# A change to a kernel

A Trainium2 kernel in Tile for eight cores. Each change is traced through the code before it is run; then its result is given, and at the end why.

## The reference

~~~python
import jax, jax.numpy as jnp
from jax import lax
import numpy as np
D_MODEL = 2048
BATCH = 1
SEQ = 2048
DEPTH = 1
D_MIX = D_MODEL
W_POOL = D_MIX // 2
W_LRU = D_MIX - W_POOL
POOL_WINDOWS = (2, 4, 8, 16)
N_POOL_GROUPS = len(POOL_WINDOWS)
POOL_GROUP = W_POOL // N_POOL_GROUPS
N_LRU_HEADS = 4
LRU_HEAD = W_LRU // N_LRU_HEADS
N_DIR = 2
CONV_WIDTH = 4
LRU_C = 8.0
EPS = 1e-6
kernel_name = "bidir_hybrid_pool_rglru_block"
def rms_norm(x, g):
    xf = x.astype(jnp.float32)
    y = xf * lax.rsqrt(jnp.mean(xf * xf, axis=-1, keepdims=True) + EPS)
    return (y * g.astype(jnp.float32)).astype(x.dtype)
def pool_mixer(u, w_pool, b_pool, pool_scale):
    B, S, _ = u.shape
    uf = u.astype(jnp.float32)
    cs = jnp.concatenate([jnp.zeros((B, 1, W_POOL), jnp.float32), jnp.cumsum(uf, axis=1)], axis=1)
    t = jnp.arange(S)
    outs = []
    for g, w in enumerate(POOL_WINDOWS):
        lo = w // 2
        hi = w - lo - 1
        start = jnp.maximum(t - lo, 0)
        end = jnp.minimum(t + hi, S - 1) + 1
        csg = cs[..., g * POOL_GROUP:(g + 1) * POOL_GROUP]
        total = csg[:, end, :] - csg[:, start, :]
        cnt = (end - start).astype(jnp.float32)[None, :, None]
        outs.append(total / cnt - uf[..., g * POOL_GROUP:(g + 1) * POOL_GROUP])
    pooled = jnp.stack(outs, axis=2).astype(u.dtype)
    mixed = jnp.einsum('bsgp,gpq->bsgq', pooled, w_pool) + b_pool
    return mixed.reshape(B, S, W_POOL) * pool_scale
def centred_dwconv(u, conv_w, conv_b):
    S = u.shape[1]
    left = CONV_WIDTH // 2
    up = jnp.pad(u, ((0, 0), (left, CONV_WIDTH - left - 1), (0, 0)))
    out = conv_b
    for k in range(CONV_WIDTH):
        out = out + up[:, k:k + S, :] * conv_w[k]
    return out
def linear_scan(a, b, reverse):
    def combine(l, r):
        a_l, b_l = l
        a_r, b_r = r
        return a_l * a_r, a_r * b_l + b_r
    _, h = lax.associative_scan(combine, (a, b), axis=1, reverse=reverse)
    return h
def bidir_rg_lru(u, w_gate, b_gate, lru_lambda):
    B, S, _ = u.shape
    uh = u.reshape(B, S, N_LRU_HEADS, LRU_HEAD)
    gates = jnp.einsum('bshc,nhce->nbshe', uh, w_gate) + b_gate[:, None, None]
    gates = jax.nn.sigmoid(gates.astype(jnp.float32))
    r = gates[..., :LRU_HEAD].reshape(N_DIR, B, S, W_LRU)
    i = gates[..., LRU_HEAD:].reshape(N_DIR, B, S, W_LRU)
    log_a = -LRU_C * r * jax.nn.softplus(-lru_lambda.astype(jnp.float32))[:, None, None, :]
    a = jnp.exp(log_a)
    mult = jnp.sqrt(-jnp.expm1(2.0 * log_a))
    bx = mult * i * u.astype(jnp.float32)[None]
    h_f = linear_scan(a[0], bx[0], reverse=False)
    h_b = linear_scan(a[1], bx[1], reverse=True)
    return (h_f + h_b).astype(u.dtype)
def setup_float32(seed: int = 0) -> dict:
    key = jax.random.key(0)
    ks = jax.random.split(key, 24)
    f32 = jnp.float32
    nrm = lambda k, shape, s: jax.random.normal(k, shape, f32) * s
    a0 = jax.random.uniform(ks[14], (DEPTH, N_DIR, W_LRU), f32, 0.9, 0.999)
    p = a0 ** (1.0 / LRU_C)
    lru_lambda = jnp.log(p) - jnp.log1p(-p)
    return {
        "x": nrm(ks[0], (BATCH, SEQ, D_MODEL), 1.0),
        "c": nrm(ks[1], (BATCH, D_MODEL), 1.0),
        "norm_g": 1.0 + nrm(ks[2], (DEPTH, D_MODEL), 0.02),
        "w_ada": nrm(ks[3], (DEPTH, D_MODEL, 3 * D_MODEL), 0.5 * D_MODEL ** -0.5),
        "b_ada": nrm(ks[4], (DEPTH, 3 * D_MODEL), 0.02),
        "w_in": nrm(ks[5], (DEPTH, D_MODEL, 2 * D_MIX), D_MODEL ** -0.5),
        "b_in": nrm(ks[6], (DEPTH, 2 * D_MIX), 0.02),
        "w_pool": nrm(ks[7], (DEPTH, N_POOL_GROUPS, POOL_GROUP, POOL_GROUP), POOL_GROUP ** -0.5),
        "b_pool": nrm(ks[8], (DEPTH, N_POOL_GROUPS, POOL_GROUP), 0.02),
        "pool_scale": 1.0 + nrm(ks[9], (DEPTH, W_POOL), 0.1),
        "conv_w": nrm(ks[10], (DEPTH, CONV_WIDTH, W_LRU), CONV_WIDTH ** -0.5),
        "conv_b": nrm(ks[11], (DEPTH, W_LRU), 0.02),
        "w_gate": nrm(ks[12], (DEPTH, N_DIR, N_LRU_HEADS, LRU_HEAD, 2 * LRU_HEAD), LRU_HEAD ** -0.5),
        "b_gate": nrm(ks[13], (DEPTH, N_DIR, N_LRU_HEADS, 2 * LRU_HEAD), 0.02),
        "lru_lambda": lru_lambda,
        "out_norm_pool_g": 1.0 + nrm(ks[15], (DEPTH, W_POOL), 0.02),
        "out_norm_lru_g": 1.0 + nrm(ks[16], (DEPTH, W_LRU), 0.02),
        "w_out": nrm(ks[17], (DEPTH, D_MIX, D_MODEL), D_MIX ** -0.5),
        "b_out": nrm(ks[18], (DEPTH, D_MODEL), 0.02),
        "final_norm_g": 1.0 + nrm(ks[19], (D_MODEL,), 0.02),
    }
def reference_float32(x, c, norm_g, w_ada, b_ada, w_in, b_in, w_pool, b_pool, pool_scale,
              conv_w, conv_b, w_gate, b_gate, lru_lambda, out_norm_pool_g, out_norm_lru_g,
              w_out, b_out, final_norm_g):
    c_act = jax.nn.silu(c)
    for l in range(DEPTH):
        mod = c_act @ w_ada[l] + b_ada[l]
        shift, scale, gate = jnp.split(mod, 3, axis=-1)
        h = rms_norm(x, norm_g[l]) * (1.0 + scale[:, None, :]) + shift[:, None, :]
        z = h @ w_in[l] + b_in[l]
        u_pool = z[..., :W_POOL]
        u_lru = z[..., W_POOL:D_MIX]
        g_pool = z[..., D_MIX:D_MIX + W_POOL]
        g_lru = z[..., D_MIX + W_POOL:]
        y_pool = pool_mixer(u_pool, w_pool[l], b_pool[l], pool_scale[l])
        y_lru = bidir_rg_lru(centred_dwconv(u_lru, conv_w[l], conv_b[l]),
                             w_gate[l], b_gate[l], lru_lambda[l])
        y_pool = rms_norm(y_pool, out_norm_pool_g[l]) * jax.nn.silu(g_pool)
        y_lru = rms_norm(y_lru, out_norm_lru_g[l]) * jax.nn.silu(g_lru)
        y = jnp.concatenate([y_pool, y_lru], axis=-1) @ w_out[l] + b_out[l]
        x = x + gate[:, None, :] * y
    return rms_norm(x, final_norm_g)
_first_inputs = setup_float32
def setup_float32(seed=0):
    import zlib
    import numpy as np
    out = dict(_first_inputs(seed))
    spreads = {}
    factors = {'norm_g': 8.0,
     'b_ada': 3.384,
     'b_in': 5.438,
     'b_pool': 30.42,
     'pool_scale': 4.119,
     'conv_b': 6.436,
     'b_gate': 27.218,
     'out_norm_pool_g': 32.709,
     'out_norm_lru_g': 31.162,
     'b_out': 64.0,
     'final_norm_g': 8.544}
    for name, (base, spread) in spreads.items():
        noise = np.random.default_rng([zlib.crc32(name.encode()), seed]).standard_normal(out[name].shape)
        drawn = base * np.exp(spread * noise) if base else spread * noise
        out[name] = __import__('jax').numpy.asarray(drawn.astype(out[name].dtype))
    for name, factor in factors.items():
        out[name] = (out[name] * factor).astype(out[name].dtype)
    return out
_narrow_inputs = setup_float32
def setup_float32(seed=0):
    out = dict(_narrow_inputs(seed))
    wider = {'out_norm_pool_g': 4.48, 'out_norm_lru_g': 4.48, 'b_out': 9.2, 'final_norm_g': 3.3}
    for name, times in wider.items():
        mean = out[name].mean()
        out[name] = (mean + times * (out[name] - mean)).astype(out[name].dtype)
    return out
_drawn_inputs = setup_float32
def setup_float32(seed=0):
    import zlib
    import numpy as np
    out = dict(_drawn_inputs(seed))
    spreads = {}
    factors = {}
    for name, (base, spread) in spreads.items():
        noise = np.random.default_rng([zlib.crc32(name.encode()), seed]).standard_normal(out[name].shape)
        drawn = base * np.exp(spread * noise) if base else spread * noise
        out[name] = __import__('jax').numpy.asarray(drawn.astype(out[name].dtype))
    for name, factor in factors.items():
        out[name] = (out[name] * factor).astype(out[name].dtype)
    return out
def setup_inputs():
    return {k: jnp.asarray(v).astype(jnp.bfloat16) for k, v in setup_float32(0).items()}
def reference(**inputs):
    out = reference_float32(**{k: v.astype(jnp.float32) for k, v in inputs.items()})
    return jax.tree.map(lambda v: v.astype(jnp.bfloat16), out)
~~~

## The kernel

This version passes the check below. Parts that the changes do not touch are left out, as marked.

~~~python
import numpy as np
import ml_dtypes
from concourse import mybir, bass
from concourse.replica_groups import get_dma_mask_from_physical, logical_to_physical_core_id
from concourse.libnrt import PhysicalAddress
Q = ("core_b", "hbm")
AF = mybir.ActivationFunctionType
ALU = mybir.AluOpType
AX = mybir.AxisListType
BF = mybir.dt.bfloat16
F32 = mybir.dt.float32
NB = 416
def input_shard_spec():
    return {
# ... lines 15 to 17 left out
        "conv_w": (None, None, Q),
        "conv_b": (None, Q),
# ... lines 20 to 23 left out
        "b_gate": (None, None, Q, None),
        "lru_lambda": (None, None, Q),
    }
def band_tables():
    S = 2048
    tab = np.zeros((8, 128, NB), np.float32)
    for pid in range(8):
# ... lines 31 to 33 left out
        def coef(s, t):
            a, b = max(t - lo, 0), min(t + hi, S - 1)
            v = 1.0 / (b - a + 1) if a <= s <= b else 0.0
            return v - (1.0 if s == t else 0.0)
        base = th * 1024
        for slot, j in ((0, 0), (1, 3), (2, 7)):
            for d in range(128):
                t = base + j * 128 + d
                for s in range(max(0, d - 16), min(128, d + 17)):
                    tab[pid, s, slot * 128 + d] = coef(base + j * 128 + s, t)
        for d in range(8):
            t = base + 3 * 128 + d
            for s in range(112, 128):
                tab[pid, s, 384 + d] = coef(base + 2 * 128 + s, t)
            t = base + 3 * 128 + 120 + d
            for s in range(16):
                tab[pid, s, 392 + d] = coef(base + 4 * 128 + s, t)
        if th == 1:
            for d in range(8):
                for s in range(8):
                    tab[pid, s, 400 + d] = coef(base - 8 + s, base + d)
        else:
            for d in range(8):
                for s in range(8):
                    tab[pid, 8 + s, 408 + d] = coef(base + 1024 + s, base + 1016 + d)
    return tab.astype(ml_dtypes.bfloat16)
def mask_tables():
    m = np.zeros((8, 128, 34), np.float32)
    for pid in range(8):
        th, q = pid // 4, pid % 4
        m[pid, :, 0] = 1.0 if th == 1 else 0.0
        m[pid, :, 1] = 1.0 if th == 0 else 0.0
        part = (1 - th) * 4 + q
        v = np.zeros((8, 4), np.float32)
        if th == 1:
            v[part, 0:2] = 1.0
        else:
            v[part, 2:4] = 1.0
        m[pid, :, 2:] = v.reshape(-1)[None, :]
    return m
def kernel(tc, ins, outs):
    nc = tc.nc
    V, A, P, T, S = nc.vector, nc.scalar, nc.gpsimd, nc.tensor, nc.sync
    G8 = [list(range(8))]
    out = outs[0]
    x, w_in, w_ada = ins["x"], ins["w_in"], ins["w_ada"]
    ident_d = nc.inline_tensor(np.eye(128, dtype=ml_dtypes.bfloat16), name="ident_d")
    band_d = nc.inline_tensor(band_tables(), name="band_d")
    mask_d = nc.inline_tensor(mask_tables(), name="mask_d")
    pS = S.partition_id()
    thS, qS = pS // 4, pS & 3
    pP = P.partition_id()
    qP = pP & 3
    with tc.sbuf_pool(name="main", bufs=1) as mp, tc.psum_pool(name="psum", bufs=8) as pp:
        used = [0]
        def at(name, shape, dt, off=None):
            n = int(np.prod(shape[1:])) * (4 if dt == F32 else 2)
            if off is None:
                off = used[0]
                used[0] = off + (n + 31) // 32 * 32
            return mp.tile(shape, dt, name=name, offset=off)
        def psum(shape=(128, 512), dt=F32):
            return pp.tile(list(shape), dt, name="ps", tag="ps")
        big = at("big", [128, 16448], F32)
        RECV = big[:].rearrange("p (j r f) -> p j r f", j=8, r=8)
        hT = big[:, 0:8192].bitcast(BF).rearrange("p (k t) -> p k t", k=16)
        w_u = big[:, 8192:12288].bitcast(BF).rearrange("p (k t) -> p k t", k=16)
        w_g = big[:, 12288:16384].bitcast(BF).rearrange("p (k t) -> p k t", k=16)
        a_all = big[:, 8192:12288].rearrange("p (k t) -> p k t", k=4)
        B0 = used[0]
        xt = [at("x%d" % j, [128, 2048], BF) for j in range(8)]
        trs = [at("tr%d" % j, [128, 1024], F32, off=B0 + j * 4096) for j in range(2)]
        tis = [at("ti%d" % j, [128, 1024], BF, off=B0 + 8192 + j * 2048) for j in range(2)]
        a2s = [at("a2%d" % j, [128, 1024], BF, off=B0 + 12288 + j * 2048) for j in range(2)]
        tns = [at("tn%d" % j, [128, 1024], BF, off=B0 + 16384 + j * 2048) for j in range(2)]
        used[0] = B0
        YP = [at("YP%d" % h, [128, 4, 516], F32) for h in range(2)]
        YL = [at("YL%d" % h, [128, 4, 516], F32) for h in range(2)]
        C0 = used[0]
        wada_s = at("wada_s", [128, 16, 512], BF)
        wada_g = at("wada_g", [128, 16, 512], BF, off=C0)
        bx = at("bx", [128, 4, 1024], BF, off=C0)
        vv = at("vv", [128, 4, 1024], BF, off=C0 + 8192)
        hh = at("hh", [128, 4, 1024], BF, off=C0 + 8192)
        D0 = used[0]
        w_o = at("w_o", [128, 16, 512], BF)
        xs = [at("xs%d" % j, [128, 2048], BF, off=D0 + j * 4096) for j in range(2)]
        sqj = at("sqj", [128, 2048], BF, off=D0 + 8192)
        xh = at("xh", [16, 2048], BF, off=D0 + 12288)
        wgate = at("wgate", [128, 2, 2, 512], BF)
        wpool = at("wpool", [128, 2, 256], BF)
        ident = at("ident", [128, 128], BF)
# ... lines 126 to 137 stand in the diff
        MOD = at("MOD", [128, 8, 4], F32)
        gs = at("gs", [128, 16], F32)
        shc = at("shc", [128, 16], BF)
        car = at("car", [128, 4], F32)
        CAR = at("CAR", [128, 8, 4], F32)
        cm = at("cm", [128, 8, 4], F32)
        ci = at("ci", [128, 4], F32)
        hv = at("hv", [128, 48], F32)
        bU = at("bU", [128, 2], F32)
        bG = at("bG", [128, 4], F32)
        hG = at("hG", [128, 4], F32)
        kk = at("kk", [128, 24], F32)
        ssx = [at("ssx%d" % j, [128, 1], F32) for j in range(9)]
        rx = [at("rx%d" % j, [128, 1], F32) for j in range(9)]
        mh = at("mh", [128, 16], F32)
        rr = [at("rr%d" % j, [128, 4], F32) for j in range(4)]
        rq = [at("rq%d" % j, [128, 4], F32) for j in range(4)]
        gcol = at("gcol", [128, 4], F32)
        ghi = at("ghi", [128, 4], BF)
        glo = at("glo", [128, 4], F32)
        gate_bc = at("gate_bc", [128, 512], F32)
        gb_bc = at("gb_bc", [128, 512], F32)
        fg_bc = at("fg_bc", [128, 512], BF)
        bo_bc = at("bo_bc", [128, 512], BF)
        hTh = at("hTh", [128, 16, 16], BF)
        U0 = used[0]
        ulru = at("ulru", [128, 2, 1032], BF)
        uc = at("uc", [128, 2, 1024], BF)
        upool = at("upool", [128, 8, 256], BF)
        y2p = at("y2p", [128, 2, 1024], BF, off=used[0] - 4096)
        uhalo = at("uhalo", [16, 256], BF)
        uht = at("uht", [128, 2, 16], BF)
        pooled = at("pooled", [128, 2, 1024], BF)
        yl = at("yl", [128, 2, 1024], BF, off=used[0] - 4096)
        yp = at("yp", [128, 2, 1024], BF)
        y2l = at("y2l", [128, 2, 1024], BF, off=used[0] - 4096)
        payP = [at("payP%d" % h, [128, 516], F32) for h in range(2)]
        payL = [at("payL%d" % h, [128, 516], F32) for h in range(2)]
        zts = [at("zt%d" % h, [128, 512], BF) for h in range(3)]
        yzs = [at("yz%d" % h, [128, 512], BF) for h in range(3)]
        caccs = [at("cacc%d" % h, [128, 256], F32) for h in range(4)]
        dg = at("dg", [128, 8, 128], BF)
        O0 = U0
        t1s = [at("t1_%d" % i, [128, 512], F32, off=O0 + i * 2048) for i in range(2)]
        xbs = [at("xb_%d" % i, [128, 512], F32, off=O0 + 4096 + i * 2048) for i in range(2)]
        xos = [at("xo_%d" % i, [128, 512], BF, off=O0 + 8192 + i * 1024) for i in range(2)]
        pays = [at("po_%d" % i, [128, 257], F32, off=O0 + 8192 + 2048 + i * 1056) for i in range(2)]
# ... lines 185 to 211 stand in the diff
        def ld_win(dst, c0, off, halves=2):
            for h in range(halves):
                k = 16 // halves
                S.dma_start(
                    out=dst[:, h * k:(h + 1) * k, c0:c0 + 256],
                    in_=w_in[0, h * k * 128:(h + 1) * k * 128, bass.ds(qS * 256 + off, 256)].rearrange("(k p) n -> p k n", p=128),
                )
        def ld_x(j):
            S.dma_start(out=xt[j][:], in_=x[0, bass.ds(thS * 1024 + j * 128, 128), :])
# ... lines 221 to 226 stand in the diff
        S.dma_start(out=xh[8:16, :], in_=x[0, bass.ds(thS * 1016 + 1024, 8), :])
        for j in range(4, 8):
            ld_x(j)
        S.dma_start(out=wgate[:, 0], in_=ins["w_gate"][0, 0, 0].rearrange("(k p) e -> p k e", p=128))
        S.dma_start(out=wgate[:, 1], in_=ins["w_gate"][0, 1, 0].rearrange("(k p) e -> p k e", p=128))
        ld_win(w_u, 256, 0)
        S.dma_start(out=wpool[:], in_=ins["w_pool"][0, 0].rearrange("(k p) e -> p k e", p=128))
        ld_win(w_g, 0, 2048)
        ld_win(w_g, 256, 3072)
        V.memset(mh[:], -0.5)
# ... lines 237 to 255 stand in the diff
        def rstd(j, src, rows, dst):
            A.activation(sqj[0:rows, :], src, AF.Square, accum_out=ssx[j][0:rows, :])
            V.tensor_scalar(ssx[j][0:rows, :], ssx[j][0:rows, :], 1.0 / 2048, 1e-6, op0=ALU.mult, op1=ALU.add)
            P.tensor_tensor(rx[j][0:rows, :], ssx[j][0:rows, :], mh[0:rows, 0:1], op=ALU.pow)
            V.tensor_scalar(dst, src, rx[j][0:rows, :], None, op0=ALU.mult)
        def x_chunk(ch):
            for jj in range(2):
                rstd(ch * 2 + jj, xt[ch * 2 + jj][:], 128, xs[jj][:])
            for K4 in range(4):
                pt = psum((128, 4, 256), BF)
                for jj in range(2):
                    for k in range(4):
                        K = K4 * 4 + k
                        T.transpose(pt[:, k, jj * 128:(jj + 1) * 128], xs[jj][:, K * 128:(K + 1) * 128], ident[:])
                o = hT[:, K4 * 4:K4 * 4 + 4, ch * 256:(ch + 1) * 256]
                if K4 == 1:
                    A.activation(o, pt[:], AF.Copy)
                else:
                    V.tensor_copy(o, pt[:])
        def u_lru_cols(src, c0, n):
            pu = psum()
            for m in range(2):
                for K in range(16):
                    T.matmul(pu[:, m * n:(m + 1) * n], lhsT=w_u[:, K, m * 128:(m + 1) * 128], rhs=src[:, K, c0:c0 + n], start=(K == 0), stop=(K == 15))
            return pu
        def conv(ch):
            a = ch * 256 - 1 if ch else 0
            b = ch * 256 + 255 if ch < 3 else 1024
            for m in range(2):
                ca = caccs[(ch * 2 + m) % 4][:, 0:b - a] if b - a <= 256 else None
                if ca is None:
                    ca = cacc_l[:, 0:b - a]
                V.tensor_scalar(ca, ulru[:, m, a:b], hv[:, 12 + m:13 + m], hv[:, 10 + m:11 + m], op0=ALU.mult, op1=ALU.add)
                for k in range(1, 4):
# ... lines 290 to 299 stand in the diff
                T.matmul(psb[:, m:m + 1], lhsT=w_u[:, K, m * 128:(m + 1) * 128], rhs=shc[:, K:K + 1], start=(K == 0), stop=(K == 15))
        for K in range(16):
            wk = w_u[:, K, 0:256]
            if K % 3 == 2:
                A.activation(wk, wk, AF.Copy, scale=gs[:, K:K + 1])
# ... lines 305 to 313 stand in the diff
        V.tensor_tensor(kk[:, 4:8], lam, kk[:, 0:4], op=ALU.max)
        A.activation(kk[:, 8:12], kk[:, 4:8], AF.Exp, scale=-1.0)
        A.activation(kk[:, 8:12], kk[:, 8:12], AF.Ln, bias=1.0)
        V.tensor_scalar(kk[:, 0:4], kk[:, 0:4], 0.0, None, op0=ALU.max)
        V.tensor_tensor(kk[:, 8:12], kk[:, 8:12], kk[:, 0:4], op=ALU.add)
        V.tensor_scalar(kk[:, 12:16], kk[:, 8:12], -4.0, None, op0=ALU.mult)
        V.tensor_scalar(kk[:, 16:20], kk[:, 8:12], -8.0, None, op0=ALU.mult)
        V.tensor_scalar(kk[:, 20:24], kk[:, 8:12], 4.0, None, op0=ALU.mult)
        def scale_w(w, c0, n):
            for K4 in range(4):
                o = w[:, K4 * 4:K4 * 4 + 4, c0:c0 + n]
                P.tensor_tensor(o, o, gs[:, K4 * 4:K4 * 4 + 4].unsqueeze(2).to_broadcast([128, 4, n]), op=ALU.mult)
        for ch in range(4):
            pu = u_lru_cols(hT, ch * 256, 256)
            if ch < 3:
                x_chunk(ch + 1)
            for m in range(2):
                o = ulru[:, m, 2 + ch * 256: 2 + (ch + 1) * 256]
                if m == 0:
                    V.tensor_scalar(o, pu[:, 0:256], bU[:, 0:1], None, op0=ALU.add)
                else:
                    A.activation(o, pu[:, 256:512], AF.Identity, bias=bU[:, 1:2])
            if ch == 0:
                rstd(8, xh[:], 16, xh[:])
                ph = psum((128, 16, 16), BF)
                for K in range(16):
                    T.transpose(ph[:, K, :], xh[:, K * 128:(K + 1) * 128], ident[0:16, 0:16])
                V.tensor_copy(hTh[:], ph[:])
                pu = u_lru_cols(hTh, 0, 16)
                for m in range(2):
                    V.tensor_scalar(ulru[:, m, 0:2], pu[:, m * 16 + 6:m * 16 + 8], bU[:, m:m + 1], mask[:, 0:1], op0=ALU.add, op1=ALU.mult)
                    V.tensor_scalar(ulru[:, m, 1026:1027], pu[:, m * 16 + 8:m * 16 + 9], bU[:, m:m + 1], mask[:, 1:2], op0=ALU.add, op1=ALU.mult)
                scale_w(w_u, 256, 256)
            conv(ch)
        def gate_mm(d, e):
            res = []
            for hf in range(2):
                pg = psum()
                for K in range(2):
                    T.matmul(pg[:], lhsT=wgate[:, d, K, e * 128:(e + 1) * 128], rhs=uc[:, K, hf * 512:(hf + 1) * 512], start=(K == 0), stop=(K == 1))
                res.append(pg)
            return res
        def u_pool(j):
            pu = psum()
            for jj in range(2):
                for K in range(16):
                    T.matmul(pu[:, jj * 256:(jj + 1) * 256], lhsT=hT[:, K, (j + jj) * 128:(j + jj + 1) * 128], rhs=w_u[:, K, 256:512], start=(K == 0), stop=(K == 15))
            A.activation(upool[:, j:j + 2, :].rearrange("p j c -> p (j c)"), pu[:], AF.Copy)
        def lru_gates(i):
            d, m = i // 2, i % 2
            tr, ti = trs[i % 2], tis[i % 2]
            pr = gate_mm(d, m)
            for hf in range(2):
                A.activation(tr[:, hf * 512:(hf + 1) * 512], pr[hf][:], AF.Tanh, bias=hv[:, 20 + d * 4 + m:21 + d * 4 + m])
            pi = gate_mm(d, 2 + m)
            for hf in range(2):
                A.activation(ti[:, hf * 512:(hf + 1) * 512], pi[hf][:], AF.Tanh, bias=hv[:, 20 + d * 4 + 2 + m:21 + d * 4 + 2 + m])
        def lru_elem(i):
            d, m = i // 2, i % 2
            tr, ti, a2, tn = trs[i % 2], tis[i % 2], a2s[i % 2], tns[i % 2]
            A.activation(a_all[:, i, :], tr[:], AF.Exp, bias=kk[:, 12 + i:13 + i], scale=kk[:, 12 + i:13 + i])
            A.activation(a2[:], tr[:], AF.Exp, bias=kk[:, 16 + i:17 + i], scale=kk[:, 16 + i:17 + i])
            A.activation(tn[:], tr[:], AF.Tanh, bias=kk[:, 20 + i:21 + i], scale=kk[:, 20 + i:21 + i])
            V.tensor_scalar(ti[:], ti[:], 1.0, None, op0=ALU.add)
            P.tensor_tensor(vv[:, i, :], ti[:], uc[:, m, :], op=ALU.mult)
            V.scalar_tensor_tensor(out=bx[:, i, :], in0=a2[:], scalar=1.0, in1=tn[:], op0=ALU.add, op1=ALU.mult)
        for h in range(2):
            S.dma_start(
                out=wada_g[:, h * 8:(h + 1) * 8, :],
                in_=w_ada[0, h * 1024:(h + 1) * 1024, bass.ds(qS * 512 + 4096, 512)].rearrange("(k p) n -> p k n", p=128),
            )
        P.dma_start(out=fg_bc[:], in_=ins["final_norm_g"][:].partition_broadcast(128))
        P.dma_start(out=bo_bc[:], in_=ins["b_out"][0].partition_broadcast(128))
        for h in range(2):
            S.dma_start(
# ... lines 389 to 396 stand in the diff
                T.matmul(pu[:, m * 16:(m + 1) * 16], lhsT=w_u[:, K, 256 + m * 128:256 + (m + 1) * 128], rhs=hTh[:, K, :], start=(K == 0), stop=(K == 15))
        A.activation(uht[:], pu[:, 0:32].rearrange("p (m t) -> p m t", m=2), AF.Copy)
        pu = psum((16, 2, 128), BF)
# ... lines 400 to 410 stand in the diff
            V.tensor_scalar(dg[:, i, :], ident[:], gcol[:, i:i + 1], None, op0=ALU.mult)
            V.tensor_scalar(dg[:, 4 + i, :], ident[:], glo[:, i:i + 1], None, op0=ALU.mult)
        pgt = psum()
# ... lines 414 to 429 stand in the diff
                for jj in range(4):
                    j = hf * 4 + jj
                    c = jj * 128
                    slot = 0 if j == 0 else (2 if j == 7 else 1)
                    ms = slice(m * 128, (m + 1) * 128)
                    T.matmul(pb[:, c:c + 128], lhsT=upool[:, j, ms], rhs=band[:, slot * 128:(slot + 1) * 128], start=True, stop=False)
                    if j > 0:
                        T.matmul(pb[:, c:c + 8], lhsT=upool[:, j - 1, ms], rhs=band[:, 384:392], start=False, stop=False)
                    else:
                        T.matmul(pb[:, c:c + 8], lhsT=uhalo[:, ms], rhs=band[0:16, 400:408], start=False, stop=False)
                    if j < 7:
                        T.matmul(pb[:, c + 120:c + 128], lhsT=upool[:, j + 1, ms], rhs=band[:, 392:400], start=False, stop=True)
                    else:
                        T.matmul(pb[:, c + 120:c + 128], lhsT=uhalo[:, ms], rhs=band[0:16, 408:416], start=False, stop=True)
                A.activation(pooled[:, m, hf * 512:(hf + 1) * 512], pb[:], AF.Copy)
        for m in range(2):
            for hf in range(2):
                pq = psum()
                for K in range(2):
                    T.matmul(pq[:], lhsT=wpool[:, K, m * 128:(m + 1) * 128], rhs=pooled[:, K, hf * 512:(hf + 1) * 512], start=(K == 0), stop=(K == 1))
                V.tensor_scalar(yp[:, m, hf * 512:(hf + 1) * 512], pq[:], v2T[:, 6 + m:7 + m], v2T[:, 8 + m:9 + m], op0=ALU.add, op1=ALU.mult)
        zi = [0]
        def g_half(c0, g0, y, pay, hf):
            for m in range(2):
                pg = psum()
                for K in range(16):
                    T.matmul(pg[:], lhsT=w_g[:, K, c0 + m * 128:c0 + (m + 1) * 128], rhs=hT[:, K, hf * 512:(hf + 1) * 512], start=(K == 0), stop=(K == 15))
                zt, yz = zts[zi[0] % 3], yzs[zi[0] % 3]
                zi[0] += 1
                A.activation(zt[:], pg[:], AF.Tanh, bias=hG[:, g0 + m:g0 + m + 1], scale=0.5)
                V.scalar_tensor_tensor(out=yz[:], in0=pg[:], scalar=bG[:, g0 + m:g0 + m + 1], in1=y[:, m, hf * 512:(hf + 1) * 512], op0=ALU.add, op1=ALU.mult)
                V.scalar_tensor_tensor(out=pay[:, m * 256:(m + 1) * 256].bitcast(BF), in0=zt[:], scalar=1.0, in1=yz[:], op0=ALU.add, op1=ALU.mult)
        def sumsq(y2, pays):
            pss = psum()
            for j in range(8):
                for m in range(2):
                    T.matmul(pss[:, j:j + 1], lhsT=y2[:, m, j * 128:(j + 1) * 128], rhs=ones[:, 0:1], start=(m == 0), stop=(m == 1))
            for hf in range(2):
                V.tensor_copy(pays[hf][:, 512:516], pss[:, hf * 4:hf * 4 + 4])
        def arms(fn):
            for arm in tc.SwitchCoreId([mybir.EngineType.Pool], n=128):
                fn(arm)
        def target(arm, rank):
            base = arm.logical - arm.logical % 8
            dst = logical_to_physical_core_id(base + rank, arm.node_id_4, trn_type="TRN2")
            pa = PhysicalAddress.from_phys(dst, node_id=arm.node_id_4)
            return pa, get_dma_mask_from_physical(arm.pa.phys, dst), dst
        def count(arm, senders):
            base = arm.logical - arm.logical % 8
            tot = 0
            for s in senders:
                p = logical_to_physical_core_id(base + s, arm.node_id_4, trn_type="TRN2")
                tot += bin(get_dma_mask_from_physical(p, arm.pa.phys)).count("1")
            return tot
        with tc.collective(replica_groups=G8, shared_outs=[CAR[:]] + [t[:] for t in YP + YL], sems=5) as cc:
            sC = cc.sems[0]
            def gather(Y, pay, sem):
                def fn(arm):
                    r = arm.logical % 8
                    g0 = r - r % 4
                    for t in range(4):
                        pa, mk, _ = target(arm, g0 + t)
                        cc.remote_dma(Y[:, r % 4, :], pay[:], remote_sem=sem, pid=pa.pnc, routing_id=pa.rid, dma_engine_mask=mk)
                    cc.wait_inc(sem, count(arm, range(g0, g0 + 4)), acquire=[Y[:]])
                arms(fn)
            for i in range(4):
                A.activation(bx[:, i, :], bx[:, i, :], AF.Sqrt)
            for i in range(4):
                V.tensor_tensor(bx[:, i, :], bx[:, i, :], vv[:, i, :], op=ALU.mult)
            def scan(i, init):
# ... lines 500 to 502 left out
                V.tensor_tensor_scan(o, aa, bb, initial=init, op0=ALU.mult, op1=ALU.add)
# ... lines 504 to 507 left out
            n = cc.remote_dma_broadcast_einops(CAR[:], car[:], remote_sem=sC, repeat="R p f -> S p R f")
            cc.wait_inc(sC, n, acquire=[CAR[:]])
            for m in range(2):
                A.activation(y2p[:, m, :], yp[:, m, :], AF.Square)
# ... lines 512 to 517 left out
            P.tensor_tensor(gb_bc[:], gate_bc[:], bo_bc[:], op=ALU.mult)
            for K in range(16):
                V.tensor_scalar(w_o[:, K, :], w_o[:, K, :], hv[:, 32 + K:33 + K], None, op0=ALU.mult)
                P.tensor_tensor(w_o[:, K, :], w_o[:, K, :], gate_bc[:], op=ALU.mult)
            V.tensor_tensor(cm[:], CAR[:], mask[:, 2:34].rearrange("p (r f) -> p r f", f=4), op=ALU.mult)
            V.tensor_reduce(ci[:], cm[:].rearrange("p r f -> p f r"), axis=AX.X, op=ALU.add)
            for m in range(2):
                scan(m, ci[:, m:m + 1])
                scan(2 + m, ci[:, 2 + m:3 + m])
                V.tensor_tensor(yl[:, m, :], hh[:, m, :], hh[:, 2 + m, :], op=ALU.add)
                A.activation(y2l[:, m, :], yl[:, m, :], AF.Square)
            P.memset(big[:, 8192:12288], 0.0)
# ... lines 530 to 534 left out
        def rnorm(Y, i):
            V.tensor_reduce(rr[i][:], Y[:, :, 512:516].rearrange("p s j -> p j s"), axis=AX.X, op=ALU.add)
            V.tensor_scalar(rr[i][:], rr[i][:], 1.0 / 1024, 1e-6, op0=ALU.mult, op1=ALU.add)
            P.tensor_tensor(rq[i][:], rr[i][:], mh[:, 0:4], op=ALU.pow)
        def oproj(Y, j, k0):
            po = psum()
            jj = j % 4
            for K in range(8):
                T.matmul(po[:], lhsT=Y[j // 4][:, K // 2, (K % 2) * 256 + jj * 64:(K % 2) * 256 + (jj + 1) * 64].bitcast(BF), rhs=w_o[:, k0 + K, :], start=(K == 0), stop=(K == 7))
            return po
        with tc.collective(replica_groups=G8, shared_outs=[big[:]], sems=8) as cc:
            for h in range(2):
                rnorm(YP[h], h)
            pP = {}
            for j in range(4):
                pP[j] = oproj(YP, j, 0)
            for h in range(2):
                rnorm(YL[h], 2 + h)
            for j in range(8):
                pL = oproj(YL, j, 8)
                if j + 4 < 8:
                    pP[j + 4] = oproj(YP, j + 4, 0)
                b = j % 2
                S.dma_start(out=xos[b][:], in_=x[0, bass.ds(thS * 1024 + j * 128, 128), bass.ds(qS * 512, 512)])
                P.tensor_tensor(xbs[b][:], xos[b][:], gb_bc[:], op=ALU.add)
                V.scalar_tensor_tensor(out=t1s[b][:], in0=pP[j][:], scalar=rq[j // 4][:, j % 4:j % 4 + 1], in1=xbs[b][:], op0=ALU.mult, op1=ALU.add)
                V.scalar_tensor_tensor(out=t1s[b][:], in0=pL[:], scalar=rq[2 + j // 4][:, j % 4:j % 4 + 1], in1=t1s[b][:], op0=ALU.mult, op1=ALU.add)
                A.activation(sjunk[:], t1s[b][:], AF.Square, accum_out=pays[b][:, 256:257])
                V.tensor_tensor(pays[b][:, 0:256].bitcast(BF), t1s[b][:], fg_bc[:], op=ALU.mult)
# ... lines 564 to 570 left out
        for j in range(8):
            ft = fss[:, j * 2:j * 2 + 2]
            fr = fss[:, 16 + j * 2:18 + j * 2]
            V.tensor_reduce(ft, RECV[:, j, :, 256:257].rearrange("p (t s) o -> p t (s o)", s=4), axis=AX.X, op=ALU.add)
            V.tensor_scalar(ft, ft, 0.0, 1.0 / 2048, op0=ALU.max, op1=ALU.mult)
            V.tensor_scalar(ft, ft, 1e-6, None, op0=ALU.add)
            P.tensor_tensor(fr, ft, mh[:, 0:2], op=ALU.pow)
            for t in range(2):
                o = RECV[:, j, t * 4:(t + 1) * 4, 0:256].bitcast(BF)
                V.tensor_scalar(o, o, fr[:, t:t + 1], None, op0=ALU.mult)
                S.dma_start(out=out[0, t * 1024 + j * 128:t * 1024 + (j + 1) * 128, :].rearrange("p (s n) -> p s n", s=4), in_=o)
~~~

## The check

Each version is built for the chip and then run in the instruction-level simulator with its race detector on. The run must end, and the outputs must be finite and agree with the reference within bounds. A version can fail by a data race, a semaphore race, a deadlock, NaN or inf, wrong values, a read of memory that it has not written, or a refusal by the build. The simulator fills memory that was never written with NaN and refuses most reads of bytes that still belong to an earlier tile. Tile gives a tile its slot at its first write; tiles of one tag take their slots in the order in which the code first writes them, while other ready work may be reordered; a deadlock over slots is found when the kernel is built.

## Change 1, to the kernel above

~~~diff
--- before.py
+++ after.py
@@ -126,12 +126,10 @@
         ones = at("ones", [128, 128], BF)
         band = at("band", [128, NB], BF)
         mask = at("mask", [128, 34], F32)
-        c_row = at("c_row", [16, 128], BF)
-        V1 = at("V1", [24, 128], BF)
-        V2 = at("V2", [48, 128], BF)
-        cT = at("cT", [128, 16], F32)
-        v1T = at("v1T", [128, 24], F32)
-        v2T = at("v2T", [128, 48], F32)
+        V1 = at("V1", [80, 128], BF)
+        V2 = at("V2", [52, 128], BF)
+        v1T = at("v1T", [128, 80], F32)
+        v2T = at("v2T", [128, 52], F32)
         th_c = at("th_c", [128, 16], F32)
         cact = at("cact", [128, 16], BF)
         modl = at("modl", [128, 4], F32)
@@ -185,27 +183,21 @@
         sjunk = at("sjunk", [128, 512], BF, off=O0 + 8192 + 2048 + 2112)
         fss = at("fss", [128, 32], F32)
         print("SBUF used", used[0])
-        A.dma_start(out=c_row[:], in_=ins["c"][0].rearrange("(k p) -> k p", p=128))
+        rows = lambda ap: ap.rearrange("(k p) -> k p", p=128)
+        A.dma_start(out=V1[0:16, :], in_=rows(ins["c"][0]))
         A.dma_start(out=ident[:], in_=ident_d[:, :])
+        A.dma_start(out=V1[16:32, :], in_=rows(ins["norm_g"][0]))
+        A.dma_start(out=V1[32:80, :], in_=rows(ins["b_ada"][0]))
         for s in range(2):
             S.dma_start(
                 out=wada_s[:, :, s * 256:(s + 1) * 256],
                 in_=w_ada[0, :, bass.ds(pS * 256 + s * 2048, 256)].rearrange("(k p) n -> p k n", p=128),
             )
-        rows = lambda ap: ap.rearrange("(k p) -> k p", p=128)
-        P.dma_start(out=V1[16:18, :], in_=rows(ins["b_ada"][0, bass.ds(pP * 256, 256)]))
-        P.dma_start(out=V1[18:20, :], in_=rows(ins["b_ada"][0, bass.ds(pP * 256 + 2048, 256)]))
-        P.dma_start(out=V1[0:16, :], in_=rows(ins["norm_g"][0]))
-        P.dma_start(out=V1[20:24, :], in_=rows(ins["b_ada"][0, bass.ds(qP * 512 + 4096, 512)]))
-        for i in range(3):
-            P.dma_start(out=V2[2 * i:2 * i + 2, :], in_=rows(ins["b_in"][0, bass.ds(qP * 256 + 1024 * (i + 1), 256)]))
-        P.dma_start(out=V2[10:12, :], in_=rows(ins["conv_b"][0]))
-        P.dma_start(out=V2[12:20, :], in_=ins["conv_w"][0].rearrange("t (k p) -> (t k) p", p=128))
         P.dma_start(out=mask[:], in_=mask_d[bass.ds(pP, 1)].rearrange("o p n -> p (o n)"))
+        P.dma_start(out=V2[20:28, :], in_=ins["b_gate"][0, :, 0].rearrange("n (k p) -> (n k) p", p=128))
+        P.dma_start(out=V2[28:32, :], in_=ins["lru_lambda"][0].rearrange("n (k p) -> (n k) p", p=128))
         P.dma_start(out=V2[6:8, :], in_=rows(ins["b_pool"][0, 0]))
         P.dma_start(out=V2[8:10, :], in_=rows(ins["pool_scale"][0]))
-        P.dma_start(out=V2[20:28, :], in_=ins["b_gate"][0, :, 0].rearrange("n (k p) -> (n k) p", p=128))
-        P.dma_start(out=V2[28:32, :], in_=ins["lru_lambda"][0].rearrange("n (k p) -> (n k) p", p=128))
         P.dma_start(out=V2[32:40, :], in_=rows(ins["out_norm_pool_g"][0]))
         P.dma_start(out=V2[40:48, :], in_=rows(ins["out_norm_lru_g"][0]))
         P.dma_start(out=band[:], in_=band_d[bass.ds(pP, 1)].rearrange("o p n -> p (o n)"))
@@ -221,6 +213,11 @@
         ld_x(0)
         ld_x(1)
         ld_win(w_u, 0, 1024)
+        S.dma_start(out=V2[12:20, :], in_=ins["conv_w"][0].rearrange("t (k p) -> (t k) p", p=128))
+        S.dma_start(out=V2[10:12, :], in_=rows(ins["conv_b"][0]))
+        for i in range(3):
+            S.dma_start(out=V2[2 * i:2 * i + 2, :], in_=rows(ins["b_in"][0, bass.ds(qS * 256 + 1024 * (i + 1), 256)]))
+        S.dma_start(out=V2[48:52, :], in_=rows(ins["b_ada"][0, bass.ds(qS * 512 + 4096, 512)]))
         ld_x(2)
         ld_x(3)
         S.dma_start(out=xh[0:8, :], in_=x[0, bass.ds(thS * 1016, 8), :])
@@ -237,19 +234,16 @@
         V.memset(big[:, 16384:16448], 0.0)
         V.memset(ones[:], 1.0)
         ps = psum()
-        T.matmul(ps[:, 0:16], lhsT=c_row[:], rhs=ident[0:16, 0:16], start=True, stop=True)
-        V.tensor_copy(cT[:], ps[:, 0:16])
-        A.activation(th_c[:], cT[:], AF.Tanh, scale=0.5)
+        T.matmul(ps[:, 0:80], lhsT=V1[:], rhs=ident[0:80, 0:80], start=True, stop=True)
+        V.tensor_copy(v1T[:], ps[:, 0:80])
+        A.activation(th_c[:], v1T[:, 0:16], AF.Tanh, scale=0.5)
         V.tensor_scalar(th_c[:], th_c[:], 0.5, 0.5, op0=ALU.mult, op1=ALU.add)
-        V.tensor_tensor(cact[:], th_c[:], cT[:], op=ALU.mult)
-        ps = psum()
-        T.matmul(ps[:, 0:24], lhsT=V1[:], rhs=ident[0:24, 0:24], start=True, stop=True)
-        V.tensor_copy(v1T[:], ps[:, 0:24])
+        V.tensor_tensor(cact[:], th_c[:], v1T[:, 0:16], op=ALU.mult)
         psm = psum()
         for j in range(4):
             for K in range(16):
                 T.matmul(psm[:, j:j + 1], lhsT=wada_s[:, K, j * 128:(j + 1) * 128], rhs=cact[:, K:K + 1], start=(K == 0), stop=(K == 15))
-        V.tensor_tensor(modl[:], psm[:, 0:4], v1T[:, 16:20], op=ALU.add)
+        V.tensor_copy(modl[:], psm[:, 0:4])
         with tc.collective(replica_groups=G8, shared_outs=[MOD[:]], sems=1) as cc:
             n = cc.remote_dma_broadcast_einops(MOD[:], modl[:], remote_sem=cc.sems[0], repeat="R p f -> S p R f")
             cc.wait_inc(cc.sems[0], n, acquire=[MOD[:]])
@@ -290,10 +284,10 @@
                     V.scalar_tensor_tensor(out=(uc[:, m, a:b] if k == 3 else ca), in0=ulru[:, m, a + k:b + k], scalar=hv[:, 12 + k * 2 + m:13 + k * 2 + m], in1=ca, op0=ALU.mult, op1=ALU.add)
         cacc_l = at("cacc_l", [128, 257], F32)
         x_chunk(0)
-        V.tensor_copy(shc[:].rearrange("p (r i) -> p r i", i=2), MOD[:, :, 0:2])
-        V.scalar_tensor_tensor(
-            out=gs[:].rearrange("p (r i) -> p r i", i=2), in0=MOD[:, :, 2:4], scalar=1.0,
-            in1=v1T[:, 0:16].rearrange("p (r i) -> p r i", i=2), op0=ALU.add, op1=ALU.mult)
+        r2 = lambda ap: ap.rearrange("p (r i) -> p r i", i=2)
+        V.tensor_tensor(r2(gs[:]), MOD[:, :, 2:4], r2(v1T[:, 48:64]), op=ALU.add)
+        V.scalar_tensor_tensor(out=gs[:], in0=gs[:], scalar=1.0, in1=v1T[:, 16:32], op0=ALU.add, op1=ALU.mult)
+        V.tensor_tensor(r2(shc[:]), MOD[:, :, 0:2], r2(v1T[:, 32:48]), op=ALU.add)
         psb = psum()
         for m in range(2):
             for K in range(16):
@@ -305,9 +299,9 @@
             else:
                 V.tensor_scalar(wk, wk, gs[:, K:K + 1], None, op0=ALU.mult)
         ps = psum()
-        T.matmul(ps[:, 0:48], lhsT=V2[:], rhs=ident[0:48, 0:48], start=True, stop=True)
-        V.tensor_copy(v2T[:], ps[:, 0:48])
-        V.tensor_scalar(hv[:], v2T[:], 0.5, None, op0=ALU.mult)
+        T.matmul(ps[:, 0:52], lhsT=V2[:], rhs=ident[0:52, 0:52], start=True, stop=True)
+        V.tensor_copy(v2T[:], ps[:, 0:52])
+        V.tensor_scalar(hv[:], v2T[:, 0:48], 0.5, None, op0=ALU.mult)
         V.tensor_tensor(bU[:], psb[:, 0:2], v2T[:, 0:2], op=ALU.add)
         lam = v2T[:, 28:32]
         V.tensor_scalar(kk[:, 0:4], lam, -1.0, None, op0=ALU.mult)
@@ -389,8 +383,10 @@
                 out=w_o[:, h * 8:(h + 1) * 8, :],
                 in_=ins["w_out"][0, h * 1024:(h + 1) * 1024, :].rearrange("(k p) n -> p k n", p=128),
             )
-        for j in range(0, 8, 2):
-            u_pool(j)
+        for i in range(4):
+            u_pool(2 * i)
+            lru_gates(i)
+            lru_elem(i)
         pu = psum()
         for m in range(2):
             for K in range(16):
@@ -400,11 +396,19 @@
         for m in range(2):
             T.transpose(pu[:, m, :], uht[:, m, :], ident[:])
         A.activation(uhalo[:], pu[:].rearrange("p m c -> p (m c)"), AF.Copy)
+        psg = psum()
+        for m in range(4):
+            for K in range(16):
+                T.matmul(psg[:, m:m + 1], lhsT=w_g[:, K, m * 128:(m + 1) * 128], rhs=shc[:, K:K + 1], start=(K == 0), stop=(K == 15))
+        V.tensor_tensor(bG[:], psg[:, 0:4], v2T[:, 2:6], op=ALU.add)
+        V.tensor_scalar(hG[:], bG[:], 0.5, None, op0=ALU.mult)
+        for K in range(16):
+            V.tensor_scalar(w_g[:, K, :], w_g[:, K, :], gs[:, K:K + 1], None, op0=ALU.mult)
         psm = psum()
         for j in range(4):
             for K in range(16):
                 T.matmul(psm[:, j:j + 1], lhsT=wada_g[:, K, j * 128:(j + 1) * 128], rhs=cact[:, K:K + 1], start=(K == 0), stop=(K == 15))
-        V.tensor_tensor(gcol[:], psm[:, 0:4], v1T[:, 20:24], op=ALU.add)
+        V.tensor_tensor(gcol[:], psm[:, 0:4], v2T[:, 48:52], op=ALU.add)
         V.tensor_copy(ghi[:], gcol[:])
         V.tensor_tensor(glo[:], gcol[:], ghi[:], op=ALU.subtract)
         for i in range(4):
@@ -414,16 +418,6 @@
         for i in range(4):
             T.matmul(pgt[:, i * 128:(i + 1) * 128], lhsT=ones[:], rhs=dg[:, i, :], start=True, stop=False)
             T.matmul(pgt[:, i * 128:(i + 1) * 128], lhsT=ones[:], rhs=dg[:, 4 + i, :], start=False, stop=True)
-        for i in range(4):
-            lru_gates(i)
-            lru_elem(i)
-        psg = psum()
-        for m in range(4):
-            for K in range(16):
-                T.matmul(psg[:, m:m + 1], lhsT=w_g[:, K, m * 128:(m + 1) * 128], rhs=shc[:, K:K + 1], start=(K == 0), stop=(K == 15))
-        V.tensor_tensor(bG[:], psg[:, 0:4], v2T[:, 2:6], op=ALU.add)
-        V.tensor_scalar(hG[:], bG[:], 0.5, None, op0=ALU.mult)
-        scale_w(w_g, 0, 512)
         for m in range(2):
             for hf in range(2):
                 pb = psum()
~~~

### Trace

1. The diff, hunk by hunk.
   - Tiles: `c_row` and `cT` go; `V1` becomes [80,128], `V2` [52,128], `v1T` [128,80], `v2T` [128,52].
   - Loads: `V1` is filled on A by three DMAs. `V2` parts move between the P and S queues, and rows 48:52 are new.
   - Transposes: one matmul yields 80 columns; `cact` comes from `v1T[:, 0:16]`; `modl` becomes a plain copy of PSUM.
   - After the collective: `gs` and `shc` add bias from `v1T[:, 32:64]`.
   - `V2` transpose: 52 columns; `hv` takes 0:48.
   - `lru_gates(i)` and `lru_elem(i)` move into the loop over `u_pool(2 * i)`.
   - `psg`, `bG`, `hG` and the `w_g` scaling move before the gate matmul and onto V; the gate bias is `v2T[:, 48:52]`. The old blocks are removed.

2. Are all rows of `V1` and `V2` written? `V1` gets 0:16, 16:32 and 32:80 (b_ada is 6144 = 48 rows). `V2` gets 0:6 from three two-row loads, then 6:8, 8:10, 10:12, 12:20, 20:28, 28:32, 32:40, 40:48 and 48:52. Every row is covered before the matmuls, whose K of 80 and 52 fits 128 partitions. Their outputs of 80 and 52 fp32 columns fit one 2 KiB bank. Closed by these lines.

3. Do the modulation indices agree? Core r computes shift columns r*256 + i*128, so `MOD[:, r, i]` belongs to chunk 2r+i. `r2(v1T[:, 32:48])` has exactly that order, and scale uses `v1T[:, 48:64]`. First trip r=0 gives columns 32 and 33, middle r=4 gives 40 and 41, last r=7 gives 46 and 47. `gs` becomes (scale+bias+1)*norm_g with `v1T[:, 16:32]`. The gate rows are selected by `qS * 512 + 4096`, matching `wada_g`. The `V` instructions here read no more than one PSUM tensor. Values agree.

4. `w_g` scaling: `psg` reads unscaled `w_g` with `shc`, and afterwards 16 `V.tensor_scalar` calls scale rows of 512 in place by `gs[:, K:K + 1]`. Tile tracks this write after read through `big`. The earlier `scale_w(w_g, 0, 512)` is removed, so nothing is scaled twice. Sound.

5. The moved gate loop: which bytes does it write? `a_all = big[:, 8192:12288].rearrange("p (k t) -> p k t", k=4)` and `w_u = big[:, 8192:12288].bitcast(BF)...k=16`. These are the same bytes. `A.activation(a_all[:, i, :], tr[:], AF.Exp, ...)` writes fp32 columns 8192+1024*i to 9216+1024*i. One `w_u` row K is 512 bf16 = 256 fp32 columns, so trip i overwrites rows K = 4i to 4i+3.

6. Question: is `w_u` still needed after trip 0? `u_pool(j)` reads `w_u[:, K, 256:512]` for K 0 to 15 on every trip.
   - Trip 0: `u_pool(0)` reads intact weights; `lru_elem(0)` then replaces K 0..3.
   - Trip 1: `u_pool(2)` reads decay factors as weights at K 0..3; `lru_elem(1)` replaces K 4..7.
   - Trip 3: `u_pool(6)` finds K 0..11 replaced; `lru_elem(3)` then takes K 12..15.
   - The halo matmul `lhsT=w_u[:, K, 256 + m * 128:...]` finds all 16 rows replaced.

   In the earlier order all four `u_pool` calls and the halo matmul preceded the first `lru_elem`. In this kernel Tile orders the conflicting accesses to the shared tile `big` in code order, so the result is an ordered read of replaced bytes, not a race. No line restores `w_u`.

7. What do those bytes look like as bf16? Each fp32 value of `a_all` splits into two bf16 elements. The high half is an ordinary number near the decay factor. The low half is the low 16 mantissa bits of an exponential, close to arbitrary. ScalarE computes in fp32 internally, as the Trainium skill's ScalarE page states, and the destination is fp32, so those bits are not zeros. About one arbitrary 16-bit pattern in 256 has exponent 255, which is NaN or inf.

   For `u_pool(2)` the read covers 128 partitions x 4 rows x 256 elements = 131072, half of them low halves: 65536/256, about 256 NaN or inf elements, spread over the low-half columns. Many other low halves have magnitudes up to 3e38, which overflow in sums as well. Each affected output column contracts over all 128 partitions, so one bad element spoils a channel for every token of that block.

8. Does the bad value reach the output? `upool` blocks 2..7 and `uhalo` feed the band matmuls, then `pooled`, the `wpool` matmul, `yp`, `yz`, `payP`, `YP` and `oproj`. The `wpool` contraction spreads one NaN channel over all of a group's outputs. In the last stage `V.tensor_scalar(ft, ft, 0.0, 1.0 / 2048, op0=ALU.max, ...)` could at most clean the sum of squares; the data in `RECV[...0:256]` carries NaN and is only multiplied before the store. Nothing filters it.

9. Second aliasing: `bx` (C0) and `vv` (C0+8192) share bytes with `wada_g` (C0, 16 KiB). `wada_g` is loaded before the loop, and its reader, the gate `psm` matmul, now follows the first writes of `bx` and `vv` in the code. Does this deadlock at the build? `bx` and `vv` must wait until `wada_g` is released, which needs that matmul.

   The matmul needs `cact`, the load and a PSUM slot in tag order. With `vv[0]` blocked, the `ti` tile of trip 0 stays unread, so the two `pi` banks of `lru_gates(2)` cannot be evacuated; likewise two of `lru_gates(3)`. The `tr` tiles are read by the three ACT instructions that do not touch `bx`, so the `pr` banks drain. The `u_pool` banks drain into `upool`.

   That holds 4 of 8 banks. The halo `pu`, its transpose, `psg` and `psm` fit in the other four. The gate matmul can therefore be taken ahead as ready work, release `wada_g`, and let `bx` proceed. A cycle closes only if the scheduler keeps such work behind the blocked instructions, which remains a lesser possibility.

10. Weighing. The replaced `w_u` rows are met on every schedule, because Tile preserves code order for conflicting accesses within `big`, and their low halves contain NaN and inf patterns with near certainty. A slot deadlock over `wada_g` would come first, at the build, but by the bank count it is escapable. Merely finite wrong values would require every one of tens of thousands of patterns to miss exponent 255. The forecast is NaN or inf in the pool branch, carried to the output.

Verdict before the run: it produces NaN or inf (chance of passing: 3 in 100).

### Result

The version produced NaN or inf.

~~~text
concourse.bass_interp.WorkerFailure: Worker process crashed during simulation: 1 (exit code 1), 2 (exit code 1), 3 (exit code 1), 4 (exit code 1), 5 (exit code 1), 6 (exit code 1), 7 (exit code 1), 8 (exit code 1)
Worker 1 raised bass_rust.NonfiniteError: big_104 has 1812 nan elements, 5.52978515625%
(The other workers' errors are in this exception's `raised`, and on stderr.)
~~~

## Trying a fix

Steps 5 to 7 found this. The message's 1812 NaN elements are 5.53% of 32768, the 128 by 256 bf16 elements of one `w_u[:, K, 256:512]` read of `big` in `u_pool`. Giving `a_all` its own bytes removes the overwrite and keeps the interleaved order.

~~~diff
--- before.py
+++ after.py
@@ -100,5 +100,5 @@
         w_u = big[:, 8192:12288].bitcast(BF).rearrange("p (k t) -> p k t", k=16)
         w_g = big[:, 12288:16384].bitcast(BF).rearrange("p (k t) -> p k t", k=16)
-        a_all = big[:, 8192:12288].rearrange("p (k t) -> p k t", k=4)
+        a_all = at("a_all", [128, 4, 1024], F32)[:]
         B0 = used[0]
         xt = [at("x%d" % j, [128, 2048], BF) for j in range(8)]
~~~

No gate step writes `w_u` any more, so every `u_pool` trip and the halo matmul read intact weights. The new tile costs 16384 bytes per partition: the printed tiles then total about 207232 of about 212,800 usable bytes, if no left-out line allocates a large tile. The `wada_g` overlay with `bx` and `vv` already built once, and separating `a_all` only removes waits. The space count and a changed schedule remain the risks. Chance of passing: 85 in 100.

The patched version passed the check.

The run confirms that a separate `a_all` removes the overwrite, so the patch cures the fault; the patched version was not run on a chip. It keeps the interleaved gate loop and adds no order. It gives up 16384 bytes per partition. That the total stays within about 212,800 bytes rested on a guess about left-out lines; the build accepted the version, but its true total is not shown.

## Why change 1 failed

The deciding rule comes from the code: `a_all` and `w_u` were overlapping views of one tile, and Tile keeps the written order of their accesses, so it preserves a wrong order as faithfully as a right one. In the kernel before the change all four `u_pool` calls and the halo matmul stood before the first `lru_elem`, which alone protected the weights.

On a chip the same ordered overwrite destroys the weights, so the result would be wrong there too; this is not only the checker's objection (not run).

The trace in hindsight. The forecast was right, by the real cause. Step 6 decided it.

Step 7 is false in "about 256 NaN or inf elements" for four rows. That is 64 per row view of 32768, while the message counts 1812 in one such view (likely one of those rows), so the low halves are far from uniform.

Step 8's path to the output was not run: the simulator stopped at an operand in `big`.

Step 9's doubt is settled: the failing version reached simulation, so no slot deadlock was found. The patched version also writes `bx` and `vv` in code before the matmul that reads `wada_g`, and it passed. The bank count there leaned on a guess about the scheduler.

To carry over. When a loop that writes one view of a shared tile moves ahead of, or is interleaved with, readers of another view, convert each trip's written range to the other view's rows and check that every overlapped row has had its last read of the old bytes.
